# A change to a kernel

A Trainium2 kernel in Tile for eight cores. Each change is traced through the code before it is run; then its result is given, and at the end why.

## The inputs

From the reference program:

~~~python
D_MODEL = 1024
BATCH = 1
SEQ = 256
DEPTH = 2
N_MIXERS = 2
N_A_LAYERS = (DEPTH + 1) // 2
N_B_LAYERS = DEPTH // 2
D_FF = ((8 * D_MODEL // 3 + 127) // 128) * 128
CHUNK = 128
A_DIM = 2 * D_MODEL
A_HEADS = 8
A_HEAD_DIM = A_DIM // A_HEADS
POOL_WINDOWS = (2, 4, 8, 16)
B_GROUPS = len(POOL_WINDOWS)
B_DIM = D_MODEL
B_GROUP_DIM = B_DIM // B_GROUPS
EPS = 1e-6
kernel_name = "hybrid_sgu_pool_macaron"
_first_inputs = setup_float32
_narrow_inputs = setup_float32
_drawn_inputs = setup_float32
def setup_float32(seed: int = 0) -> dict:
    key = jax.random.key(0)
    ks = jax.random.split(key, 16)
    f32 = jnp.float32
    nrm = lambda k, shape, fan_in: jax.random.normal(k, shape, f32) * (fan_in ** -0.5)
    gain = lambda k, shape: 1.0 + 0.02 * jax.random.normal(k, shape, f32)
    return {
        "x": jax.random.normal(ks[0], (BATCH, SEQ, D_MODEL), f32),
        "ffn_norm": gain(ks[1], (DEPTH, 2, D_MODEL)),
        "ffn_w_in": nrm(ks[2], (DEPTH, 2, D_MODEL, 2 * D_FF), D_MODEL),
        "ffn_w_out": nrm(ks[3], (DEPTH, 2, D_FF, D_MODEL), D_FF),
        "mix_norm": gain(ks[4], (DEPTH, D_MODEL)),
        "a_w_in": nrm(ks[5], (N_A_LAYERS, D_MODEL, 2 * A_DIM), D_MODEL),
        "a_v_norm": gain(ks[6], (N_A_LAYERS, A_DIM)),
        "a_w_s": nrm(ks[7], (N_A_LAYERS, A_HEADS, CHUNK, CHUNK), CHUNK),
        "a_b_s": 1.0 + 0.02 * jax.random.normal(ks[8], (N_A_LAYERS, A_HEADS, CHUNK), f32),
        "a_w_out": nrm(ks[9], (N_A_LAYERS, A_DIM, D_MODEL), A_DIM),
        "b_w_in": nrm(ks[10], (N_B_LAYERS, D_MODEL, B_DIM), D_MODEL),
        "b_w_grp": nrm(ks[11], (N_B_LAYERS, B_GROUPS, B_GROUP_DIM, B_GROUP_DIM), B_GROUP_DIM),
        "b_scale": gain(ks[12], (N_B_LAYERS, B_DIM)),
        "b_w_out": nrm(ks[13], (N_B_LAYERS, B_DIM, D_MODEL), B_DIM),
        "final_norm": gain(ks[14], (D_MODEL,)),
    }
def setup_float32(seed=0):
    import zlib
    import numpy as np
    out = dict(_first_inputs(seed))
    spreads = {}
    factors = {'ffn_norm': 3.848,
     'mix_norm': 3.021,
     'a_v_norm': 7.393,
     'a_b_s': 5.636,
     'b_scale': 5.43,
     'final_norm': 2.873}
    for name, (base, spread) in spreads.items():
        noise = np.random.default_rng([zlib.crc32(name.encode()), seed]).standard_normal(out[name].shape)
        drawn = base * np.exp(spread * noise) if base else spread * noise
        out[name] = __import__('jax').numpy.asarray(drawn.astype(out[name].dtype))
    for name, factor in factors.items():
        out[name] = (out[name] * factor).astype(out[name].dtype)
    return out
def setup_float32(seed=0):
    out = dict(_narrow_inputs(seed))
    wider = {'a_v_norm': 4.45, 'a_b_s': 4.11, 'b_scale': 5.43, 'final_norm': 3.24}
    for name, times in wider.items():
        mean = out[name].mean()
        out[name] = (mean + times * (out[name] - mean)).astype(out[name].dtype)
    return out
def setup_float32(seed=0):
    import zlib
    import numpy as np
    out = dict(_drawn_inputs(seed))
    spreads = {}
    factors = {}
    for name, (base, spread) in spreads.items():
        noise = np.random.default_rng([zlib.crc32(name.encode()), seed]).standard_normal(out[name].shape)
        drawn = base * np.exp(spread * noise) if base else spread * noise
        out[name] = __import__('jax').numpy.asarray(drawn.astype(out[name].dtype))
    for name, factor in factors.items():
        out[name] = (out[name] * factor).astype(out[name].dtype)
    return out
def setup_inputs():
    return {k: jnp.asarray(v).astype(jnp.bfloat16) for k, v in setup_float32(0).items()}
~~~

## The kernel

This version passes the check below.

~~~python
import numpy as np
import ml_dtypes
from concourse import bass, mybir
BF = mybir.dt.bfloat16
F32 = mybir.dt.float32
I32 = mybir.dt.int32
ALU = mybir.AluOpType
ACTF = mybir.ActivationFunctionType
EPS = 1e-6
FF = 2816
FS = FF // 8
KT = 8
TOK = 128
TS = 16
C0, C1, C2 = 1.87634851, -1.2516003, 0.37525261
MANUAL = True
def input_shard_spec():
    allx = ("core_a", "core_b", "hbm")
    return {
        "ffn_w_out": (None, None, allx, None),
        "a_v_norm": (None, allx),
        "a_w_s": (None, allx, None, None),
        "a_b_s": (None, allx, None),
        "a_w_out": (None, allx, None),
        "b_w_in": (None, None, allx),
        "b_w_grp": (None, ("core_a", "core_b"), "hbm", None),
        "b_scale": (None, ("core_a", "core_b")),
        "b_w_out": (None, ("core_a", "core_b"), None),
    }
def _tables():
    ident = np.eye(128, dtype=np.float32)
    mask = np.triu(np.ones((128, 128), np.float32))
    ones = np.full((128, 128), 1.0 / 1024.0, np.float32)
    common = np.concatenate([ident, mask, ones], axis=1)
    tok = np.arange(128) // 8
    sel = (tok[:, None] == tok[None, :]).astype(np.float32) / 1024.0
    exact = np.concatenate([ident, sel], axis=1)
    bands = np.zeros((8, 128, 3, 128), np.float32)
    s = np.arange(128)[:, None]
    t = np.arange(128)[None, :]
    for r in range(8):
        w = (2, 4, 8, 16)[r // 2]
        cnt = np.minimum(t + 1, w).astype(np.float32)
        inb = ((s <= t) & (s > t - w)).astype(np.float32)
        bands[r, :, 0] = inb / cnt - ident
        bands[r, :, 1] = inb / w - ident
        bands[r, :, 2] = ((s - 128) > (t - w)).astype(np.float32) / w
    return common.astype(ml_dtypes.bfloat16), exact, bands.reshape(8 * 128, 384).astype(ml_dtypes.bfloat16)
def kernel(tc, ins, outs):
    nc = tc.nc
    out = outs[0]
    common_np, exact_np, bands_np = _tables()
    common_d = nc.inline_tensor(common_np, name="k_common")
    exact_d = nc.inline_tensor(exact_np, name="k_exact")
    bands_d = nc.inline_tensor(bands_np, name="k_bands")
    nc.scalar.preload_act_table_set("gelu_apprx_tanh_and_others")
    pid = nc.sync.partition_id()
    from contextlib import ExitStack
    with ExitStack() as es:
        pool = es.enter_context(tc.sbuf_pool(name="w", bufs=1))
        rot = es.enter_context(tc.sbuf_pool(name="rot", bufs=2))
        psum = es.enter_context(tc.psum_pool(name="ps", bufs=1))
        def pt(shape, tag, dt=F32):
            n = int(np.prod(shape[1:]))
            bank = 512 if dt == F32 else 1024
            t = psum.tile([128, bank], dt, name=tag, tag=tag, bufs={"mm": 3, "o": 2, "red": 1, "st": 1, "warm": 1}[tag])
            v = t[0:shape[0], 0:n]
            return v if len(shape) == 2 else v.rearrange("p (a b) -> p a b", b=shape[2])
        one1 = pool.tile([128, 128], BF, name="one1")
        nc.gpsimd.memset(one1[:], 1.0)
        bsp = pool.tile([128, 128], BF, name="bsp")
        nc.gpsimd.memset(bsp[:], 0.0)
        onef = pool.tile([128, 128], F32, name="onef")
        nc.gpsimd.memset(onef[:], 1.0)
        xr = [pool.tile([128, 1024], BF, name=f"xr{h}") for h in range(2)]
        nc.sync.dma_start(out=xr[0][:], in_=ins["x"][0, 0:128, :])
        common = pool.tile([128, 384], BF, name="common")
        nc.sync.dma_start(out=common[:], in_=common_d[:, :])
        ident, mask, ones = common[:, 0:128], common[:, 128:256], common[:, 256:384]
        vrow = pool.tile([50, 128], BF, name="vrow")
        nc.sync.dma_start(out=vrow[0:32], in_=ins["ffn_norm"][:, :, :].flatten().rearrange("(a b) -> a b", b=128))
        nc.sync.dma_start(out=vrow[32:48], in_=ins["mix_norm"][:, :].flatten().rearrange("(a b) -> a b", b=128))
        nc.sync.dma_start(out=vrow[48:50], in_=ins["b_scale"][:, :].flatten().rearrange("(a b) -> a b", b=128))
        pending = []
        def load(dst, src):
            pending.append((dst, src))
        def pump(n, gate=True):
            for i in range(min(n, len(pending))):
                dst, src = pending.pop(0)
                if gate and i == 0:
                    first = dst
                    while len(first.shape) > 2:
                        first = first[:, 0]
                    nc.gpsimd.memset(first[0:1, 0:2], 0.0)
                nc.sync.dma_start(out=dst, in_=src)
        def load_ffn(i, n, split):
            wi = pool.tile([128, KT, 2, FS], BF, name=f"wi{i}{n}")
            src = ins["ffn_w_in"][i, n].rearrange("(k p) (g c) -> p k g c", p=128, g=2)
            for k0 in range(0, KT, split):
                for g in range(2):
                    load(wi[:, k0:k0 + split, g], src[:, k0:k0 + split, g, bass.ds(pid * FS, FS)])
            wo = pool.tile([128, 3, 1024], BF, name=f"wo{i}{n}")
            so = ins["ffn_w_out"][i, n]
            for k in range(2):
                load(wo[:, k], so[k * 128:(k + 1) * 128, :])
            load(wo[0:96, 2], so[256:352, :])
            return wi, wo
        W = {}
        W[0] = load_ffn(0, 0, 2)
        pump(8, gate=False)
        nc.sync.dma_start(out=xr[1][:], in_=ins["x"][0, 128:256, :])
        xo = pool.tile([32, 1024], BF, name="xo")
        for h in range(2):
            load(xo[h * TS:(h + 1) * TS], ins["x"][0, bass.ds(pid * TS + h * 128, TS), :])
        awi = pool.tile([128, KT, 2, 256], BF, name="awi")
        src = ins["a_w_in"][0].rearrange("(k p) (g c) -> p k g c", p=128, g=2)
        for g in (1, 0):
            for k0 in range(0, KT, 4):
                load(awi[:, k0:k0 + 4, g], src[:, k0:k0 + 4, g, bass.ds(pid * 256, 256)])
        pump(9, gate=False)
        vn = pool.tile([128, 256], BF, name="vn")
        load(vn[:], ins["a_v_norm"][0].partition_broadcast(128))
        wsr = pool.tile([128, 128], BF, name="wsr")
        load(wsr[:], ins["a_w_s"][0, 0])
        load(bsp[0:1], ins["a_b_s"][0])
        awo = pool.tile([128, 2, 1024], BF, name="awo")
        for k in range(2):
            load(awo[:, k], ins["a_w_out"][0, k * 128:(k + 1) * 128, :])
        bwg = pool.tile([128, 256], BF, name="bwg")
        load(bwg[:], ins["b_w_grp"][0, 0])
        bwo = pool.tile([128, 2, 1024], BF, name="bwo")
        for k in range(2):
            load(bwo[:, k], ins["b_w_out"][0, k * 128:(k + 1) * 128, :])
        W[2] = load_ffn(0, 1, 2)
        W[3] = load_ffn(1, 0, 2)
        bwi = pool.tile([128, KT, 128], BF, name="bwi")
        for k0 in range(0, KT, 4):
            load(bwi[:, k0:k0 + 4], ins["b_w_in"][0, k0 * 128:(k0 + 4) * 128, :].rearrange("(k p) c -> p k c", p=128))
        band = pool.tile([128, 3, 128], BF, name="band")
        load(band[:].rearrange("p a b -> p (a b)"), bands_d[bass.ds(pid * 128, 128), :])
        exact = pool.tile([128, 256], F32, name="exact")
        load(exact[:], exact_d[:, :])
        identf, sel = exact[:, 0:128], exact[:, 128:256]
        W[5] = load_ffn(1, 1, 2)
        gfin = pool.tile([128, 128], BF, name="gfin")
        load(gfin[:], ins["final_norm"][:].rearrange("(k p) -> k p", p=128).unsqueeze(0).to_broadcast([TS, 8, 128]))
        DEFER = (2, 3, 5)
        rs = [pool.tile([128, 8, 128], BF, name=f"rs{i}") for i in range(12)]
        ag = [pool.tile([128, 8, 128], BF, name=f"ag{i}") for i in range(12)]
        sq_recv = [pool.tile([128, 8, 1], F32, name=f"sqr{i}") for i in range(2)]
        rcol = {(L, h): pool.tile([128, 1], F32, name=f"rc{L}{h}") for L in (1, 4) for h in range(2)}
        rbs = {(L, h): pool.tile([128, 8, TS], F32, name=f"rb{L}{h}") for L in DEFER for h in range(2)}
        cc = es.enter_context(tc.collective(
            replica_groups=[list(range(8))],
            shared_outs=[t[:] for t in rs + ag + sq_recv + list(rbs.values()) + list(rcol.values())],
            sems=36,
        ))
        sems = list(cc.sems)
        es.enter_context(tc.manual_schedule())
        def gather(dst, src, sem, pattern="R p f -> S p R f"):
            n = cc.remote_dma_broadcast_einops(dst, src, remote_sem=sem, repeat=pattern)
            cc.wait_inc(sem, n, acquire=[dst])
        def col_chain(p, scale, parts, done):
            m, y, b, c, d = (rot.tile([parts, 1], F32, name=f"cc{i}", tag=f"cc{i}_{parts}", bufs=3) for i in range(5))
            v = nc.vector
            return [
                lambda: v.tensor_scalar(m[:], p, scale, EPS, ALU.mult, ALU.add),
                lambda: v.tensor_scalar(y[:].bitcast(I32), m[:].bitcast(I32), -0.5, float(0x5F3759DF), ALU.mult, ALU.add),
                lambda: v.scalar_tensor_tensor(b[:], y[:], m[:], y[:], ALU.mult, ALU.mult),
                lambda: v.tensor_scalar(c[:], b[:], C2, C1, ALU.mult, ALU.add),
                lambda: v.tensor_scalar(d[:], c[:], b[:], C0, ALU.mult, ALU.add),
                lambda: done(d[:], y[:]),
            ]
        def times(dst, src):
            return lambda d, y: nc.vector.tensor_scalar(dst, src, d, y, ALU.mult, ALU.mult)
        def run(*lists):
            lists = [list(l) for l in lists]
            while any(lists):
                for l in lists:
                    if l:
                        l.pop(0)()
        def chain(p, eps_scale, shape, out_fn):
            m, y, a, b, c, d = (rot.tile(shape, F32, name=f"ch{i}", tag=f"ch{i}_{shape[1]}") for i in range(6))
            v = nc.vector
            return [
                lambda: v.tensor_scalar(m[:], p, eps_scale, EPS, ALU.mult, ALU.add),
                lambda: v.tensor_scalar(y[:].bitcast(I32), m[:].bitcast(I32), -0.5, float(0x5F3759DF), ALU.mult, ALU.add),
                lambda: v.tensor_tensor(a[:], y[:], y[:], ALU.mult),
                lambda: v.tensor_tensor(b[:], a[:], m[:], ALU.mult),
                lambda: v.tensor_scalar(c[:], b[:], C2, C1, ALU.mult, ALU.add),
                lambda: v.tensor_tensor(d[:], c[:], b[:], ALU.mult),
                lambda: out_fn(y, d),
            ]
        pw = pt([128, 128], "warm")
        def warm(n):
            for _ in range(n):
                nc.tensor.matmul(pw, one1[:], one1[:], start=True, stop=True)
        warm(24)
        psv = pt([128, 50], "st", BF)
        nc.tensor.transpose(psv, vrow[:], ident[0:50, 0:50])
        vec = pool.tile([128, 50], F32, name="vec")
        nc.vector.tensor_copy(vec[:], psv)
        def gvec(i):
            return vec[:, i * 8:(i + 1) * 8]
        GAIN = {0: gvec(0), 2: gvec(1), 3: gvec(2), 5: gvec(3), 1: gvec(4), 4: gvec(5)}
        hT, rb, st = {}, {}, {}
        xres = [None, None]
        def stream_in(h):
            t = pool.tile([128, 8, 128], BF, name=f"h0{h}")
            junk = rot.tile([128, 1024], BF, name="junk", tag="junk")
            ss = rot.tile([128, 1], F32, name="ss", tag="ss")
            for lo, hi, tag in ((0, 3, "o"), (3, 6, "o"), (6, 8, "red")):
                ps = pt([128, hi - lo, 128], tag, BF)
                for k in range(lo, hi):
                    nc.tensor.transpose(ps[:, k - lo], xr[h][:, k * 128:(k + 1) * 128], ident)
                if hi < 8:
                    nc.vector.tensor_tensor(t[:, lo:hi], ps, GAIN[0][:, lo:hi].unsqueeze(2).to_broadcast([128, hi - lo, 128]), ALU.mult)
                else:
                    for k in range(lo, hi):
                        nc.scalar.activation(t[:, k], ps[:, k - lo], ACTF.Copy, scale=GAIN[0][:, k:k + 1])
            nc.scalar.activation(junk[:], xr[h][:], ACTF.Square, accum_out=ss[:])
            st[f"ss{h}"] = ss
            hT[0, h] = lambda k: t[:, k]
        def row_rstd(key, col, diag_now=True):
            diag = rot.tile([128, 128], F32, name="diag", tag="diag")
            def mm():
                p = pt([128, 128], "st")
                nc.tensor.matmul(p, onef[:], diag[:], start=True, stop=True)
                r = pool.tile([128, 128], F32, name=f"rbd{key[0]}{key[1]}")
                nc.scalar.copy(r[:], p)
                rb[key] = r[:]
            if col is None:
                return times(diag[:], ident), mm
            nc.vector.tensor_scalar(diag[:], ident, col, None, ALU.mult)
            return mm
        def stream_rstd(h):
            done, mm = row_rstd((0, h), None)
            return col_chain(st[f"ss{h}"][:], 1.0 / 1024.0, 128, done), mm
        def own_rows():
            pso = pt([128, 8, 32], "red", BF)
            for k in range(KT):
                nc.tensor.transpose(pso[:, k], xo[:, k * 128:(k + 1) * 128], ident[0:32, 0:32])
            for h in range(2):
                t = rot.tile([128, TS, 8], F32, name=f"xres{h}", tag=f"xres{h}", bufs=2)
                nc.vector.tensor_copy(t[:].rearrange("p t k -> p k t"), pso[:, :, h * TS:(h + 1) * TS])
                xres[h] = t
        def prep_spatial():
            psw = pt([128, 128], "red", BF)
            nc.tensor.transpose(psw, wsr[:], ident)
            wsT = pool.tile([128, 128], BF, name="wsT")
            nc.vector.tensor_tensor(wsT[:], psw, mask, ALU.mult)
            st["wsT"] = wsT
        def prep_pool_weights():
            psg = pt([128, 2, 128], "red", BF)
            for k in range(2):
                nc.tensor.transpose(psg[:, k], bwg[:, k * 128:(k + 1) * 128], ident)
            gT = pool.tile([128, 2, 128], BF, name="gT")
            for k in range(2):
                nc.vector.tensor_scalar(gT[:, k], psg[:, k], vec[:, 48 + k:49 + k], None, ALU.mult)
            w2 = pool.tile([128, 1024], BF, name="w2")
            for b in range(2):
                po = pt([128, 512], "mm")
                for k in range(2):
                    nc.tensor.matmul(po, gT[:, k], bwo[:, k, b * 512:(b + 1) * 512], start=k == 0, stop=k == 1)
                nc.scalar.copy(w2[:, b * 512:(b + 1) * 512], po)
            st["w2"] = w2
        def out_parts(idx, n_k, lhs, rhs):
            box = {}
            def head(k):
                if "p" not in box:
                    box["p"] = [pt([128, 4, TOK], "o") for _ in range(2)]
                for mt in range(8):
                    nc.tensor.matmul(box["p"][mt // 4][:, mt % 4], lhs(k, mt), rhs(k), start=k == 0 and mt % 4 == 0, stop=False)
            def last(b):
                if "p" not in box:
                    box["p"] = [pt([128, 4, TOK], "o") for _ in range(2)]
                if b == 0:
                    box["send"] = rot.tile([128, 8, TS, 8], BF, name="send", tag="send")
                k = n_k - 1
                p, send = box["p"][b], box["send"]
                for m in range(4):
                    nc.tensor.matmul(p[:, m], lhs(k, b * 4 + m), rhs(k), start=k == 0 and m == 0, stop=m == 3)
                sv = send[:].rearrange("p s t m -> p m (s t)")[:, b * 4:b * 4 + 4]
                if b == 0:
                    nc.vector.tensor_copy(sv, p)
                else:
                    nc.scalar.copy(sv, p)
                    n = cc.remote_dma_broadcast_einops(
                        rs[idx][:], send[:].rearrange("p s t m -> p s (t m)"), remote_sem=sems[2 * idx],
                        rearrange="R p S f -> S p R f")
                    cc.wait_inc(sems[2 * idx], n, acquire=[rs[idx][:]])
                    pump(3)
            return head, last
        def hand_over(L, h):
            t = ag[2 * L + h]
            hT[L + 1, h] = lambda k: t[:].rearrange("p r (t k) -> p (r t) k", k=8)[:, :, k]
        def red(L, h, sq_act=True):
            if L == 5:
                return red_final(h)
            idx = 2 * L + h
            p = pt([128, TS, 8], "red")
            for r in range(8):
                nc.tensor.matmul(p.rearrange("p t k -> p (t k)"), ident, rs[idx][:, r], start=r == 0, stop=r == 7)
            xn = rot.tile([128, TS, 8], F32, name=f"xres{h}", tag=f"xres{h}", bufs=2)
            scale = 1.0 if L in (1, 4) else 0.25
            nc.vector.scalar_tensor_tensor(xn[:], p, scale, xres[h][:], ALU.mult, ALU.add)
            xres[h] = xn
            gain = GAIN[L + 1].unsqueeze(1).to_broadcast([128, TS, 8])
            sq = rot.tile([128, TS, 8], BF, name="sq", tag="sq")
            if sq_act:
                nc.scalar.activation(sq[:], xn[:], ACTF.Square)
            hs = rot.tile([128, TS, 8], BF, name="hs", tag="hs")
            nc.vector.tensor_tensor(hs[:], xn[:], gain, ALU.mult)
            gather(ag[idx][:], hs[:].rearrange("p t k -> p (t k)"), sems[2 * idx + 1])
            hand_over(L, h)
            pump(2)
            if not sq_act:
                nc.vector.tensor_tensor(sq[:], xn[:], xn[:], ALU.mult)
            if L == 4:
                pf = pt([128, 128], "red")
                nc.tensor.transpose(pf, xn[:].rearrange("p t k -> p (t k)"), identf)
                xf = pool.tile([128, 128], F32, name=f"xf{h}")
                nc.scalar.copy(xf[:], pf)
                st[f"xf{h}"] = xf
            def stat_row():
                p = pt([128, TS], "st")
                for k in range(KT):
                    nc.tensor.matmul(p, ones, sq[:, :, k], start=k == 0, stop=k == KT - 1)
                def spread(y, d):
                    r = rot.tile([128, TS], F32, name="rown", tag="rown")
                    nc.vector.scalar_tensor_tensor(r[:], d[:], C0, y[:], ALU.add, ALU.mult)
                    t = rbs[L + 1, h]
                    gather(t[:], r[:], sems[26 + 2 * DEFER.index(L + 1) + h])
                    rb[L + 1, h] = t[:].rearrange("p r t -> p (r t)")
                return chain(p, 1.0, [128, TS], spread)
            def stat_col():
                p = pt([TS, 1], "st")
                for k in range(KT):
                    nc.tensor.matmul(p, sq[:, :, k], ones[:, 0:1], start=k == 0, stop=k == KT - 1)
                def spread(d, y):
                    r = rot.tile([TS, 1], F32, name="rcown", tag="rcown")
                    nc.vector.tensor_tensor(r[:], d, y, ALU.mult)
                    gather(rcol[L + 1, h][:], r[:], sems[32 + 2 * (1, 4).index(L + 1) + h], "R t f -> S (R t) f")
                return col_chain(p, 1.0, TS, spread)
            return stat_row if (L + 1) in DEFER else stat_col
        def red_final(h):
            p = pt([128, 128], "red")
            for r in range(8):
                nc.tensor.matmul(p, rs[10 + h][:, r], ident, start=r == 0, stop=r == 7)
            xn = rot.tile([128, 128], F32, name="xnf", tag="xnf")
            nc.vector.scalar_tensor_tensor(xn[:], p, 0.25, st[f"xf{h}"][:], ALU.mult, ALU.add)
            junk = rot.tile([128, 128], F32, name="junkf", tag="junkf")
            q = rot.tile([128, 1], F32, name="qf", tag="qf")
            nc.scalar.activation(junk[:], xn[:], ACTF.Square, accum_out=q[:])
            xg = rot.tile([128, 128], F32, name="xgf", tag="xgf")
            nc.gpsimd.tensor_tensor(xg[:], xn[:], gfin[:], ALU.mult)
            def stat_mm():
                p = pt([128, 1], "st")
                nc.tensor.matmul(p, sel, q[:], start=True, stop=True)
                def finish(d, y):
                    o = rot.tile([128, 128], BF, name="of", tag="of")
                    nc.vector.tensor_scalar(o[:], xg[:], d, y, ALU.mult, ALU.mult)
                    gather(ag[10 + h][:], o[:], sems[2 * (10 + h) + 1])
                    nc.sync.dma_start(
                        out=out[0, h * 128:(h + 1) * 128, :].rearrange("(r t) (k p) -> (t k) r p", t=TS, p=128), in_=ag[10 + h][:])
                return col_chain(p, 1.0, 128, finish)
            return stat_mm
        def ffn_step(L, h, prev):
            wi, wo = W[L]
            hk = hT[L, h]
            acts = [None] * 3
            ms = [128, 128, 96]
            box, zs = {}, {}
            def z(j):
                m = ms[j]
                r = rb[L, h][0:m].unsqueeze(1).to_broadcast([m, 2, TOK])
                zt = rot.tile([128, 2, TOK], F32, name="z", tag="z", bufs=4)
                nc.vector.tensor_tensor(zt[0:m], box[j][0:m], r, ALU.mult)
                s = rot.tile([128, TOK], F32, name="silu", tag="silu", bufs=4)
                nc.scalar.activation(s[0:m], zt[0:m, 0], ACTF.Tanh, scale=0.5)
                zs[j] = zt, s
            def s1(j):
                m = ms[j]
                zt, s = zs[j]
                nc.vector.scalar_tensor_tensor(s[0:m], s[0:m], 1.0, zt[0:m, 0], ALU.add, ALU.mult)
            def s2(j):
                m = ms[j]
                zt, s = zs[j]
                a = rot.tile([128, TOK], BF, name="act", tag="act", bufs=6)
                nc.vector.tensor_tensor(a[0:m], s[0:m], zt[0:m, 1], ALU.mult)
                acts[j] = a
            def grp(j, g):
                m = ms[j]
                if g == 0:
                    box[j] = pt([128, 2, TOK], "mm")
                p = box[j]
                for k in range(KT):
                    nc.tensor.matmul(p[0:m, g], wi[:, k, g, j * 128:j * 128 + m], hk(k), start=g == 0 and k == 0, stop=g == 1 and k == KT - 1)
            def all_k():
                for j in range(3):
                    box[j] = pt([128, 2, TOK], "mm")
                for k in range(KT):
                    if k == 7:
                        rstd_mm[0]()
                    for g in range(2):
                        for j in range(3):
                            m = ms[j]
                            nc.tensor.matmul(box[j][0:m, g], wi[:, k, g, j * 128:j * 128 + m], hk(k), start=g == 0 and k == 0, stop=g == 1 and k == KT - 1)
            second = out_parts(2 * L + h, 3, lambda k, mt: wo[0:ms[k], k, mt * 128:(mt + 1) * 128], lambda k: acts[k][0:ms[k]])
            if (L, h) == (0, 0):
                all_k()
                z(0), z(1)
                yield
                s1(0), s2(0), z(2), s1(1), s2(1), s1(2), s2(2)
                yield
                second[0](0)
                second[0](1)
                second[1](0)
                second[1](1)
                return
            if (L, h) == (0, 1):
                grp(0, 0), grp(0, 1)
                rstd_mm[1]()
                z(0), s1(0), s2(0)
                yield
                grp(1, 0), grp(1, 1)
                z(1), s1(1), s2(1)
                grp(2, 0), grp(2, 1)
                z(2)
                second[0](0)
                stat = red(0, 0)
                second[0](1)
                s1(2), s2(2)
                run(stat())
                second[1](0)
                second[1](1)
                return
            stat = ops = None
            grp(0, 0)
            grp(0, 1)
            z(0)
            grp(1, 0)
            s1(0), s2(0)
            grp(1, 1)
            z(1)
            grp(2, 0)
            stat = red(*prev)
            grp(2, 1)
            z(2)
            s1(1), s2(1)
            second[0](0)
            ops = stat()
            second[0](1)
            for f in ops[:2]:
                f()
            s1(2)
            for f in ops[2:3]:
                f()
            s2(2)
            for f in ops[3:]:
                f()
            second[1](0)
            second[1](1)
            yield
        def sgu_parts(h):
            hk = hT[1, h]
            box = {}
            def v():
                box["v"] = p = pt([128, 256], "mm")
                for k in range(KT):
                    nc.tensor.matmul(p, hk(k), awi[:, k, 1], start=k == 0, stop=k == KT - 1)
            def v_act():
                gv = rot.tile([128, 256], F32, name="gv", tag="gv")
                nc.scalar.activation(gv[:], box["v"], ACTF.Gelu_apprx_tanh, scale=rcol[1, h][:])
                junk = rot.tile([128, 256], F32, name="junkv", tag="junkv")
                ss = rot.tile([128, 1], F32, name="ssv", tag="ssv")
                nc.scalar.activation(junk[:], gv[:], ACTF.Square, accum_out=ss[:])
                gather(sq_recv[h][:], ss[:], sems[24 + h])
                gg = rot.tile([128, 256], BF, name="gg", tag="gg")
                nc.gpsimd.tensor_tensor(gg[:], gv[:], vn[:], ALU.mult)
                box["gg"] = gg
            def u():
                box["u"] = p = pt([128, 2, TOK], "mm")
                for m in range(2):
                    for k in range(KT):
                        nc.tensor.matmul(p[:, m], awi[:, k, 0, m * 128:(m + 1) * 128], hk(k), start=m == 0 and k == 0, stop=m == 1 and k == KT - 1)
            def u_act():
                z = rot.tile([128, 2, TOK], F32, name="uz", tag="uz")
                nc.vector.tensor_tensor(z[:], box["u"], rb[1, h].unsqueeze(1).to_broadcast([128, 2, TOK]), ALU.mult)
                uT = rot.tile([128, 2, TOK], F32, name="uT", tag="uT")
                nc.scalar.activation(uT[:], z[:], ACTF.Gelu_apprx_tanh)
                box["uT"] = uT
            def gate_chain():
                s1 = rot.tile([128, 1], F32, name="s1", tag="s1")
                box["wr"] = wr = rot.tile([128, 128], BF, name="wr", tag="wr")
                return [lambda: nc.vector.reduce_sum(s1[:], sq_recv[h][:, :, 0], axis=mybir.AxisListType.X)] + col_chain(
                    s1[:], 1.0 / 2048.0, 128, times(wr[:], st["wsT"][:]))
            def gate_bias():
                box["g"] = p = pt([128, 2, TOK], "mm")
                for m in range(2):
                    nc.tensor.matmul(p[:, m], one1[:], bsp[:], start=m == 0, stop=False)
            def gate():
                p = box["g"]
                a = rot.tile([128, 2, TOK], BF, name="acta", tag="acta")
                for m in range(2):
                    nc.tensor.matmul(p[:, m], box["gg"][:, m * 128:(m + 1) * 128], box["wr"][:], start=False, stop=m == 1)
                nc.vector.tensor_tensor(a[:], box["uT"][:], p, ALU.mult)
                box["a"] = a
            head, last = out_parts(
                2 + h, 2, lambda k, mt: awo[:, k, mt * 128:(mt + 1) * 128], lambda k: box["a"][:, k])
            def second():
                head(0)
                last(0)
                last(1)
            return v, v_act, u, u_act, gate_chain, gate_bias, gate, second
        def sgu_layer():
            v, v_act, u, u_act, gate_chain, gate_bias, gate, second = sgu_parts(0)
            v()
            stat = red(0, 1, sq_act=False)
            mm = row_rstd((1, 0), rcol[1, 0][:])
            v_act()
            u()
            ops = stat()
            mm()
            gate_bias()
            run(ops[:-1])
            ops[-1]()
            u_act()
            gates = gate_chain()
            v1, v_act1, u1, u_act1, gate_chain1, gate_bias1, gate1, second1 = sgu_parts(1)
            run(gates)
            v1()
            gate()
            second()
            pump(3)
            mm = row_rstd((1, 1), rcol[1, 1][:])
            v_act1()
            u1()
            mm()
            u_act1()
            prep_pool_weights()
            run(gate_chain1())
            stat = red(1, 0)
            gate_bias1()
            gate1()
            ops = stat()
            second1()
            run(ops)
        def pool_parts(h):
            hk = hT[4, h]
            box = {}
            def pm():
                box["p"] = p = pt([128, 128], "mm")
                for k in range(KT):
                    nc.tensor.matmul(p, hk(k), bwi[:, k], start=k == 0, stop=k == KT - 1)
            def scaled():
                pS = pool.tile([128, 128], BF, name=f"pS{h}")
                nc.vector.tensor_scalar(pS[:], box["p"], rcol[4, h][:], None, ALU.mult)
                st[f"pS{h}"] = pS
            def mix():
                p = pt([128, 128], "mm")
                if h == 0:
                    nc.tensor.matmul(p, st["pS0"][:], band[:, 0], start=True, stop=True)
                else:
                    nc.tensor.matmul(p, st["pS0"][:], band[:, 2], start=True, stop=False)
                    nc.tensor.matmul(p, st["pS1"][:], band[:, 1], start=False, stop=True)
                a = rot.tile([128, 128], BF, name="pmix", tag="pmix")
                nc.vector.tensor_copy(a[:], p)
                box["a"] = a
            head, last = out_parts(
                8 + h, 1, lambda k, mt: st["w2"][:, mt * 128:(mt + 1) * 128], lambda k: box["a"][:])
            return pm, scaled, mix, last
        def pool_layer():
            pm, scaled, mix, last = pool_parts(0)
            pm()
            stat = red(3, 1)
            scaled()
            ops = stat()
            mix()
            run(ops[:2])
            last(0)
            last(1)
            run(ops[2:])
            pm, scaled, mix, last = pool_parts(1)
            pm()
            stat = red(4, 0)
            scaled()
            mix()
            ops = stat()
            last(0)
            last(1)
            run(ops)
        rstd_mm = [None, None]
        stream_in(0)
        ops, rstd_mm[0] = stream_rstd(0)
        run(ops)
        first = ffn_step(0, 0, None)
        next(first)
        stream_in(1)
        next(first)
        ops, rstd_mm[1] = stream_rstd(1)
        run(ops)
        second = ffn_step(0, 1, (0, 0))
        next(second)
        for _ in first:
            pass
        own_rows()
        prep_spatial()
        for _ in second:
            pass
        sgu_layer()
        prev = (1, 1)
        for L in (2, 3):
            for h in range(2):
                for _ in ffn_step(L, h, prev):
                    pass
                prev = (L, h)
        pool_layer()
        prev = (4, 1)
        for h in range(2):
            for _ in ffn_step(5, h, prev):
                pass
            prev = (5, h)
        warm(24)
        run(red(*prev)())
~~~

## The check

Each version is built for the chip and then run in the instruction-level simulator with its race detector on. The run must end, and the outputs must be finite and agree with the reference within bounds. A version can fail by a data race, a semaphore race, a deadlock, NaN or inf, wrong values, a read of memory that it has not written, or a refusal by the build. The simulator fills memory that was never written with NaN and refuses most reads of bytes that still belong to an earlier tile. Tile gives a tile its slot at its first write; tiles of one tag take their slots in the order in which the code first writes them, while other ready work may be reordered; a deadlock over slots is found when the kernel is built.

## Change 1, to the kernel above

~~~diff
--- before.py
+++ after.py
@@ -53,8 +53,6 @@
     common_d = nc.inline_tensor(common_np, name="k_common")
     exact_d = nc.inline_tensor(exact_np, name="k_exact")
     bands_d = nc.inline_tensor(bands_np, name="k_bands")
-    nc.scalar.preload_act_table_set("gelu_apprx_tanh_and_others")
-    pid = nc.sync.partition_id()
     from contextlib import ExitStack
     with ExitStack() as es:
         pool = es.enter_context(tc.sbuf_pool(name="w", bufs=1))
@@ -75,12 +73,13 @@
         xr = [pool.tile([128, 1024], BF, name=f"xr{h}") for h in range(2)]
         nc.sync.dma_start(out=xr[0][:], in_=ins["x"][0, 0:128, :])
         common = pool.tile([128, 384], BF, name="common")
-        nc.sync.dma_start(out=common[:], in_=common_d[:, :])
+        nc.scalar.dma_start(out=common[:], in_=common_d[:, :])
         ident, mask, ones = common[:, 0:128], common[:, 128:256], common[:, 256:384]
-        vrow = pool.tile([50, 128], BF, name="vrow")
-        nc.sync.dma_start(out=vrow[0:32], in_=ins["ffn_norm"][:, :, :].flatten().rearrange("(a b) -> a b", b=128))
-        nc.sync.dma_start(out=vrow[32:48], in_=ins["mix_norm"][:, :].flatten().rearrange("(a b) -> a b", b=128))
-        nc.sync.dma_start(out=vrow[48:50], in_=ins["b_scale"][:, :].flatten().rearrange("(a b) -> a b", b=128))
+        vrow = pool.tile([32, 128], BF, name="vrow")
+        nc.scalar.dma_start(out=vrow[:], in_=ins["ffn_norm"][:, :, :].flatten().rearrange("(a b) -> a b", b=128))
+        nc.scalar.preload_act_table_set("gelu_apprx_tanh_and_others")
+        vrow2 = pool.tile([18, 128], BF, name="vrow2")
+        pid = nc.sync.partition_id()
         pending = []
         def load(dst, src):
             pending.append((dst, src))
@@ -107,8 +106,11 @@
             return wi, wo
         W = {}
         W[0] = load_ffn(0, 0, 2)
-        pump(8, gate=False)
-        nc.sync.dma_start(out=xr[1][:], in_=ins["x"][0, 128:256, :])
+        pump(5, gate=False)
+        nc.scalar.dma_start(out=xr[1][:], in_=ins["x"][0, 128:256, :])
+        pump(6, gate=False)
+        nc.scalar.dma_start(out=vrow2[0:16], in_=ins["mix_norm"][:, :].flatten().rearrange("(a b) -> a b", b=128))
+        nc.scalar.dma_start(out=vrow2[16:18], in_=ins["b_scale"][:, :].flatten().rearrange("(a b) -> a b", b=128))
         xo = pool.tile([32, 1024], BF, name="xo")
         for h in range(2):
             load(xo[h * TS:(h + 1) * TS], ins["x"][0, bass.ds(pid * TS + h * 128, TS), :])
@@ -117,7 +119,7 @@
         for g in (1, 0):
             for k0 in range(0, KT, 4):
                 load(awi[:, k0:k0 + 4, g], src[:, k0:k0 + 4, g, bass.ds(pid * 256, 256)])
-        pump(9, gate=False)
+        pump(6, gate=False)
         vn = pool.tile([128, 256], BF, name="vn")
         load(vn[:], ins["a_v_norm"][0].partition_broadcast(128))
         wsr = pool.tile([128, 128], BF, name="wsr")
@@ -146,19 +148,20 @@
         load(gfin[:], ins["final_norm"][:].rearrange("(k p) -> k p", p=128).unsqueeze(0).to_broadcast([TS, 8, 128]))
         DEFER = (2, 3, 5)
         rs = [pool.tile([128, 8, 128], BF, name=f"rs{i}") for i in range(12)]
-        ag = [pool.tile([128, 8, 128], BF, name=f"ag{i}") for i in range(12)]
+        ag = [pool.tile([128, 8, 128], BF, name=f"ag{i}") for i in range(10)]
+        fin = [pool.tile([64, 8, 256], BF, name=f"fin{h}") for h in range(2)]
         sq_recv = [pool.tile([128, 8, 1], F32, name=f"sqr{i}") for i in range(2)]
         rcol = {(L, h): pool.tile([128, 1], F32, name=f"rc{L}{h}") for L in (1, 4) for h in range(2)}
         rbs = {(L, h): pool.tile([128, 8, TS], F32, name=f"rb{L}{h}") for L in DEFER for h in range(2)}
         cc = es.enter_context(tc.collective(
             replica_groups=[list(range(8))],
-            shared_outs=[t[:] for t in rs + ag + sq_recv + list(rbs.values()) + list(rcol.values())],
+            shared_outs=[t[:] for t in rs + ag + fin + sq_recv + list(rbs.values()) + list(rcol.values())],
             sems=36,
         ))
         sems = list(cc.sems)
         es.enter_context(tc.manual_schedule())
-        def gather(dst, src, sem, pattern="R p f -> S p R f"):
-            n = cc.remote_dma_broadcast_einops(dst, src, remote_sem=sem, repeat=pattern)
+        def gather(dst, src, sem, pattern="R p f -> S p R f", sizes=None):
+            n = cc.remote_dma_broadcast_einops(dst, src, remote_sem=sem, repeat=pattern, sizes=sizes)
             cc.wait_inc(sem, n, acquire=[dst])
         def col_chain(p, scale, parts, done):
             m, y, b, c, d = (rot.tile([parts, 1], F32, name=f"cc{i}", tag=f"cc{i}_{parts}", bufs=3) for i in range(5))
@@ -196,10 +199,12 @@
             for _ in range(n):
                 nc.tensor.matmul(pw, one1[:], one1[:], start=True, stop=True)
         warm(24)
-        psv = pt([128, 50], "st", BF)
-        nc.tensor.transpose(psv, vrow[:], ident[0:50, 0:50])
         vec = pool.tile([128, 50], F32, name="vec")
-        nc.vector.tensor_copy(vec[:], psv)
+        def gains(lo, hi, src):
+            psv = pt([128, hi - lo], "st", BF)
+            nc.tensor.transpose(psv, src, ident[0:hi - lo, 0:hi - lo])
+            nc.vector.tensor_copy(vec[:, lo:hi], psv)
+        gains(0, 32, vrow[:])
         def gvec(i):
             return vec[:, i * 8:(i + 1) * 8]
         GAIN = {0: gvec(0), 2: gvec(1), 3: gvec(2), 5: gvec(3), 1: gvec(4), 4: gvec(5)}
@@ -290,13 +295,16 @@
                         rearrange="R p S f -> S p R f")
                     cc.wait_inc(sems[2 * idx], n, acquire=[rs[idx][:]])
                     pump(3)
+                    if idx == 11:
+                        nc.gpsimd.tensor_copy(fin[0][0:1, 0, 0:2], fin[0][0:1, 0, 0:2])
+                        store(0)
             return head, last
         def hand_over(L, h):
             t = ag[2 * L + h]
             hT[L + 1, h] = lambda k: t[:].rearrange("p r (t k) -> p (r t) k", k=8)[:, :, k]
-        def red(L, h, sq_act=True):
+        def red(L, h, sq_act=True, between=None):
             if L == 5:
-                return red_final(h)
+                return red_final(h, between)
             idx = 2 * L + h
             p = pt([128, TS, 8], "red")
             for r in range(8):
@@ -309,6 +317,8 @@
             sq = rot.tile([128, TS, 8], BF, name="sq", tag="sq")
             if sq_act:
                 nc.scalar.activation(sq[:], xn[:], ACTF.Square)
+            if between:
+                between()
             hs = rot.tile([128, TS, 8], BF, name="hs", tag="hs")
             nc.vector.tensor_tensor(hs[:], xn[:], gain, ALU.mult)
             gather(ag[idx][:], hs[:].rearrange("p t k -> p (t k)"), sems[2 * idx + 1])
@@ -343,12 +353,17 @@
                     gather(rcol[L + 1, h][:], r[:], sems[32 + 2 * (1, 4).index(L + 1) + h], "R t f -> S (R t) f")
                 return col_chain(p, 1.0, TS, spread)
             return stat_row if (L + 1) in DEFER else stat_col
-        def red_final(h):
+        def store(h):
+            nc.sync.dma_start(
+                out=out[0, h * 128:(h + 1) * 128, :].rearrange("(r t) (k p) -> (t k) r p", t=TS, p=256), in_=fin[h][:])
+        def red_final(h, between=None):
             p = pt([128, 128], "red")
             for r in range(8):
                 nc.tensor.matmul(p, rs[10 + h][:, r], ident, start=r == 0, stop=r == 7)
             xn = rot.tile([128, 128], F32, name="xnf", tag="xnf")
             nc.vector.scalar_tensor_tensor(xn[:], p, 0.25, st[f"xf{h}"][:], ALU.mult, ALU.add)
+            if between:
+                between()
             junk = rot.tile([128, 128], F32, name="junkf", tag="junkf")
             q = rot.tile([128, 1], F32, name="qf", tag="qf")
             nc.scalar.activation(junk[:], xn[:], ACTF.Square, accum_out=q[:])
@@ -357,12 +372,13 @@
             def stat_mm():
                 p = pt([128, 1], "st")
                 nc.tensor.matmul(p, sel, q[:], start=True, stop=True)
+                box = fin[h]
                 def finish(d, y):
                     o = rot.tile([128, 128], BF, name="of", tag="of")
                     nc.vector.tensor_scalar(o[:], xg[:], d, y, ALU.mult, ALU.mult)
-                    gather(ag[10 + h][:], o[:], sems[2 * (10 + h) + 1])
-                    nc.sync.dma_start(
-                        out=out[0, h * 128:(h + 1) * 128, :].rearrange("(r t) (k p) -> (t k) r p", t=TS, p=128), in_=ag[10 + h][:])
+                    gather(box[:], o[:], sems[2 * (10 + h) + 1], "R (t j) p -> S t R (j p)", {"j": 2})
+                    if h == 1:
+                        store(1)
                 return col_chain(p, 1.0, 128, finish)
             return stat_mm
         def ffn_step(L, h, prev):
@@ -389,17 +405,36 @@
                 a = rot.tile([128, TOK], BF, name="act", tag="act", bufs=6)
                 nc.vector.tensor_tensor(a[0:m], s[0:m], zt[0:m, 1], ALU.mult)
                 acts[j] = a
+            def zg2():
+                m = ms[2]
+                zt = rot.tile([128, TOK], F32, name="zg", tag="zg")
+                nc.vector.tensor_tensor(zt[0:m], box[2][0:m, 0], rb[L, h][0:m], ALU.mult)
+                s = rot.tile([128, TOK], F32, name="silu", tag="silu", bufs=4)
+                nc.scalar.activation(s[0:m], zt[0:m], ACTF.Tanh, scale=0.5)
+                zs[2] = zt[:].unsqueeze(1), s
+            def sr2():
+                m = ms[2]
+                s = zs[2][1]
+                nc.vector.tensor_tensor(s[0:m], s[0:m], rb[L, h][0:m], ALU.mult)
+            def a2():
+                m = ms[2]
+                a = rot.tile([128, TOK], BF, name="act", tag="act", bufs=6)
+                nc.vector.tensor_tensor(a[0:m], zs[2][1][0:m], box[2][0:m, 1], ALU.mult)
+                acts[2] = a
             def grp(j, g):
                 m = ms[j]
                 if g == 0:
                     box[j] = pt([128, 2, TOK], "mm")
                 p = box[j]
                 for k in range(KT):
-                    nc.tensor.matmul(p[0:m, g], wi[:, k, g, j * 128:j * 128 + m], hk(k), start=g == 0 and k == 0, stop=g == 1 and k == KT - 1)
+                    nc.tensor.matmul(p[0:m, g], wi[:, k, g, j * 128:j * 128 + m], hk(k), start=k == 0, stop=k == KT - 1)
             def all_k():
                 for j in range(3):
                     box[j] = pt([128, 2, TOK], "mm")
                 for k in range(KT):
+                    if k == 4:
+                        stream_in(1)
+                        stream_rstd_start(1)
                     if k == 7:
                         rstd_mm[0]()
                     for g in range(2):
@@ -409,9 +444,7 @@
             second = out_parts(2 * L + h, 3, lambda k, mt: wo[0:ms[k], k, mt * 128:(mt + 1) * 128], lambda k: acts[k][0:ms[k]])
             if (L, h) == (0, 0):
                 all_k()
-                z(0), z(1)
-                yield
-                s1(0), s2(0), z(2), s1(1), s2(1), s1(2), s2(2)
+                z(0), z(1), s1(0), z(2), s2(0), s1(1), s1(2), s2(1), s2(2)
                 yield
                 second[0](0)
                 second[0](1)
@@ -420,22 +453,24 @@
                 return
             if (L, h) == (0, 1):
                 grp(0, 0), grp(0, 1)
+                yield
                 rstd_mm[1]()
-                z(0), s1(0), s2(0)
-                yield
+                z(0)
                 grp(1, 0), grp(1, 1)
-                z(1), s1(1), s2(1)
-                grp(2, 0), grp(2, 1)
-                z(2)
+                z(1), s1(0), s2(0)
+                grp(2, 0)
+                zg2()
+                grp(2, 1)
+                s1(1), s1(2), sr2(), s2(1), a2()
                 second[0](0)
                 stat = red(0, 0)
                 second[0](1)
-                s1(2), s2(2)
-                run(stat())
+                ops = stat()
+                run(ops[:2])
                 second[1](0)
                 second[1](1)
+                run(ops[2:])
                 return
-            stat = ops = None
             grp(0, 0)
             grp(0, 1)
             z(0)
@@ -444,23 +479,21 @@
             grp(1, 1)
             z(1)
             grp(2, 0)
-            stat = red(*prev)
+            zg2()
+            stat = red(*prev, between=lambda: s1(1))
+            s1(2), s2(1), sr2()
             grp(2, 1)
-            z(2)
-            s1(1), s2(1)
+            a2()
             second[0](0)
             ops = stat()
             second[0](1)
-            for f in ops[:2]:
-                f()
-            s1(2)
-            for f in ops[2:3]:
-                f()
-            s2(2)
-            for f in ops[3:]:
-                f()
+            n = 3 if len(ops) == 7 else 2
+            run(ops[:n])
             second[1](0)
+            tail = len(ops) if prev[0] == 5 else len(ops) - 2
+            run(ops[n:tail])
             second[1](1)
+            run(ops[tail:])
             yield
         def sgu_parts(h):
             hk = hT[1, h]
@@ -476,9 +509,12 @@
                 ss = rot.tile([128, 1], F32, name="ssv", tag="ssv")
                 nc.scalar.activation(junk[:], gv[:], ACTF.Square, accum_out=ss[:])
                 gather(sq_recv[h][:], ss[:], sems[24 + h])
-                gg = rot.tile([128, 256], BF, name="gg", tag="gg")
-                nc.gpsimd.tensor_tensor(gg[:], gv[:], vn[:], ALU.mult)
-                box["gg"] = gg
+                box["gv"] = gv
+            def gg():
+                g = rot.tile([128, 256], BF, name="gg", tag="gg")
+                nc.vector.tensor_tensor(g[:], box["gv"][:], vn[:], ALU.mult)
+                box["gg"] = g
+            v.gg = gg
             def u():
                 box["u"] = p = pt([128, 2, TOK], "mm")
                 for m in range(2):
@@ -516,36 +552,36 @@
         def sgu_layer():
             v, v_act, u, u_act, gate_chain, gate_bias, gate, second = sgu_parts(0)
             v()
-            stat = red(0, 1, sq_act=False)
             mm = row_rstd((1, 0), rcol[1, 0][:])
             v_act()
+            stat = red(0, 1, sq_act=False, between=v.gg)
             u()
             ops = stat()
             mm()
             gate_bias()
-            run(ops[:-1])
-            ops[-1]()
+            gates = gate_chain()
+            run(gates, ops)
             u_act()
-            gates = gate_chain()
             v1, v_act1, u1, u_act1, gate_chain1, gate_bias1, gate1, second1 = sgu_parts(1)
-            run(gates)
+            gate()
             v1()
-            gate()
             second()
             pump(3)
             mm = row_rstd((1, 1), rcol[1, 1][:])
             v_act1()
+            v1.gg()
             u1()
             mm()
             u_act1()
             prep_pool_weights()
+            gate_bias1()
             run(gate_chain1())
             stat = red(1, 0)
-            gate_bias1()
             gate1()
             ops = stat()
+            run(ops[:4])
             second1()
-            run(ops)
+            run(ops[4:])
         def pool_parts(h):
             hk = hT[4, h]
             box = {}
@@ -573,35 +609,33 @@
         def pool_layer():
             pm, scaled, mix, last = pool_parts(0)
             pm()
-            stat = red(3, 1)
             scaled()
-            ops = stat()
             mix()
-            run(ops[:2])
             last(0)
             last(1)
-            run(ops[2:])
+            stat = red(3, 1)
+            run(stat())
             pm, scaled, mix, last = pool_parts(1)
             pm()
             stat = red(4, 0)
             scaled()
             mix()
             ops = stat()
+            run(ops[:3])
             last(0)
             last(1)
+            run(ops[3:])
+        rstd_mm = [None, None]
+        def stream_rstd_start(h):
+            ops, rstd_mm[h] = stream_rstd(h)
             run(ops)
-        rstd_mm = [None, None]
         stream_in(0)
-        ops, rstd_mm[0] = stream_rstd(0)
-        run(ops)
+        stream_rstd_start(0)
         first = ffn_step(0, 0, None)
         next(first)
-        stream_in(1)
-        next(first)
-        ops, rstd_mm[1] = stream_rstd(1)
-        run(ops)
         second = ffn_step(0, 1, (0, 0))
         next(second)
+        gains(32, 50, vrow2[:])
         for _ in first:
             pass
         own_rows()
~~~

### Trace

1. Hunks in order.
 - Start-up: `preload_act_table_set` and `pid` move down; `common`, `xr[1]` and the gain rows load from `nc.scalar`; `vrow` splits into [32,128] and `vrow2` [18,128]; pump counts become 5, 6, 6.
 - `ag` shrinks to 10 tiles, `fin` [64,8,256] x2 joins `shared_outs`, `gather` takes `sizes`.
 - `gains` fills `vec` in two parts through PSUM tag `st`.
 - `last` with `idx == 11` adds a gpsimd copy and `store(0)`.
 - `red` and `red_final` gain `between`; the final gather uses a new pattern.
 - The third FFN block uses `zg2`, `sr2`, `a2` and tag `zg`; `grp` changes start/stop; `all_k` hosts `stream_in(1)`.
 - `ffn_step`, `sgu_layer`, `pool_layer` and the main sequence are reordered; `gg` moves to VectorE.

2. Do the early loads still all exist? `load_ffn(0, 0, 2)` queues 4·2 + 3 = 11; pump(5) and pump(6) drain 11. Then 2 for `xo` and 4 for `awi` make 6, drained by pump(6). `pid` is assigned before `load_ffn` first uses it. Nothing is missing.

3. Are later loads emitted before their readers? Remaining queue: vn, wsr, bsp, awo x2, bwg, bwo x2 (8), W2 (to 19), W3 (to 30), bwi (32), band (33), exact (34), W5 (45), gfin (46). Step (0,0) pumps 3, so wsr precedes `prep_spatial`. Step (0,1) pumps 2 + 3 = 8, so awo, bwg and bwo are in. SGU pumps 2, 3, 3, 2, 3 to reach 21, covering W2. Each FFN step adds 5: 26, 31 (W3 needs 30 before step (3,0)), 36, 41. The pool layer needs 33 and later exact at 34. Its new order pumps 3 then 2, reaching 46 before layer 5. Every reader has its load.

4. Is `vec` read before it is written? `gains(0, 32, vrow[:])` precedes `stream_in(0)`, which reads columns 0:8. `gains(32, 50, vrow2[:])` follows `next(second)`, which stops after `grp(0, 0), grp(0, 1)`. The first reader of columns 32:40 is `red(0, 0)` in the rest of `second`. Rows 0:16 hold mix_norm (2·1024/128), rows 16:18 the 256-long b_scale shard. Columns 48 and 49 therefore keep their meaning.

5. Does `stream_in(1)` inside `all_k` disturb the open sums? The sums hold the three `mm` banks. The transposes go to `o`, `o` and `red`, and a two-byte transpose clears bits only in its own bank. At k=7 `rstd_mm[0]` takes `st`, freed once VectorE copies the gains. `diag` has two slots: the first waits for that matmul, the second is written by chain 1. VectorE's chain 1 waits only on ACT's Square of `xr[1]`, not on k=7. No circle of waits, and `hT[0, 1]` exists before `ffn_step(0, 1, ...)` starts.

6. `grp` now starts with `start=k == 0` for both g in one bank. Does the second start destroy the first half? At g=1, k=0 the bank's bits clear; the Trainium skill's PSUM page says `first_mm` clears bits over the zero region, not data. The g=0 half already had its k=7 matmul, and nothing adds to it again. Only two groups open at once would lose a sum, and these run one after the other. `all_k`, whose groups interleave, retains `start=g == 0 and k == 0`; its first g=1 write finds clear bits and overwrites. Both forms give right sums.

7. `zg2` reads `box[2][0:m, 0]` before `grp(2, 1)` writes the same bank. That is a collision if unordered. The read and the later write are in one tile, and Tile serializes two engines in one bank of a tensor, so the matmul waits. `a2` follows `grp(2, 1)` and has one PSUM input, which VectorE allows.

8. Arithmetic of block 2: `zt` = p0·r, s = tanh(zt/2), `s1(2)` gives (s+1)·zt with `zt[:].unsqueeze(1)` indexed `[0:m, 0]`, `sr2` multiplies by r, `a2` by p1. Formerly (s+1)·z0·(p1·r). Equal. `sr2` and `s1(2)` precede `a2` in both callers, and `acts[2]` exists before `last(0)`.

9. Chain slices in the general step: a row chain has 7 entries, n=3, tail=5, so entries 0–2, 3–4, 5–6 run. A column chain has 6, n=2, tail=4, or 6 when `prev[0] == 5`. All entries run once, and `rb` or `rcol` is set before the next step. In (0,1), `ops[:2]` and `ops[2:]` cover all six.

10. SGU. `v_act` sets `box["gv"]` before `between=v.gg`. `stat()` writes the only `st` slot, then `mm()` wants it before `ops[0]` has been issued. Can this lock? The PE waits for VectorE's `ops[0]`; in `run(gates, ops)` that follows `gates[0]`, a `reduce_sum` over `sq_recv[0]`. Its data come from every core's gather in `v_act`, issued before `mm` and depending only on `v` and `rcol[1, 0]`. Nothing there needs the blocked matmul, so the wait ends. `u_act` comes after `mm` sets `rb[1, 0]`, and `gate` has gg, wr and uT.

11. `mm` slots in SGU: v, u, g, v1, u1, po, po, g1. By the time v1 is written, v has been read; u1 takes u after `u_act`; po takes g after `gate`; po takes v1; g1 takes u1 after `u_act1`. With readers issued before each reuse, three slots suffice.

12. Pool layer: `scaled` for half 0 reads `rcol[4, 0]`, produced by `red(3, 0)` in step (3,1). `red(3, 1)` with its whole chain now precedes `pool_parts(1)`, so `hT[4, 1]` and `rcol[4, 1]` exist. `red(4, 0)` follows the sends of `rs[8]`.

13. Final layout: source partition q = t·8 + k goes to partition q//2, column (q%2)·128 + p. That is t·4 + k//2 and d = (k//2)·256 + (k%2)·128 + p. `store` uses t=16, p=256, so (t k) with four k: the same map. The DMA page warns against a non-leading dim stepping partitions; `j` is such a dim at the source. How the helper splits this transfer is not printed, so this remains an exposure. Count n comes from the same call.

14. `store(0)`: in step (5,1) `tail` is 6, so `finish` traces the gather into `fin[0]` before `last(1)` with idx 11. The gpsimd copy reads and writes `fin[0][0:1, 0, 0:2]` in SBUF, after `acquire=[dst]`; the store reads it after the copy. Every core has sent its part before blocking there, since the gather precedes the copy. `store(1)` follows its own gather.

15. `ag` indices: `red` uses 2L+h up to 9, and `red_final` uses only `fin`. Space grows by about 4 KiB for `fin` and 1 KiB for `zg`, less elsewhere; small.

16. Weighing: no fault found on the printed lines. The riskiest access is the partition-splitting gather into `fin`, closed on layout by `"(r t) (k p) -> (t k) r p", t=TS, p=256` and on order by `cc.wait_inc(sem, n, acquire=[dst])`; its lowering is the main doubt. The forecast is a pass.

Verdict before the run: it passes the check (chance of passing: 83 in 100).

### Result

The version passed the check.

## Why change 1 passed

A near version read memory that it had not written, or went out of bounds:

~~~text
concourse.bass_interp.WorkerFailure: Worker process crashed during simulation: 1 (exit code 1), 2 (exit code 1), 3 (exit code 1), 4 (exit code 1), 5 (exit code 1), 6 (exit code 1), 7 (exit code 1), 8 (exit code 1)
Worker 1 raised RuntimeError: Attempt to read data for sbuf tensor fin0_181 (id: 55) accessed memory that's uninitialized
(The other workers' errors are in this exception's `raised`, and on stderr.)
~~~

From that version to this one:

~~~diff
--- before.py
+++ after.py
@@ -491,7 +491,8 @@
             run(ops[:n])
             second[1](0)
-            run(ops[n:-2])
+            tail = len(ops) if prev[0] == 5 else len(ops) - 2
+            run(ops[n:tail])
             second[1](1)
-            run(ops[-2:])
+            run(ops[tail:])
             yield
         def sgu_parts(h):
~~~

The place most easily broken is the early read of `fin[0]`. `last(1)` with `idx == 11` issues `nc.gpsimd.tensor_copy(fin[0][0:1, 0, 0:2], fin[0][0:1, 0, 0:2])` and `store(0)`. The bytes come from `finish`, run by the last of the six `col_chain` entries that the `stat_mm` of `red_final(0)` returns; it calls `gather(box[:], o[:], ...)`.

Only step (5,1) has `prev[0] == 5`. There `n` is 2 and `tail = len(ops) if prev[0] == 5 else len(ops) - 2` gives 6. `run(ops[n:tail])` therefore issues entries 2 to 5, the gather and its `cc.wait_inc(sem, n, acquire=[dst])` among them, before `second[1](1)`.

The near version ran `ops[n:-2]`, entries 2 and 3, then `second[1](1)`, then `ops[-2:]`. The copy and the store stood ahead of the gather, and all eight workers crashed; worker 1 named `fin0_181` as uninitialized. The message names no reader; the Pool copy is the likely one.

The rule is a settled fact on the collective: `wait_inc` executes nothing by default and makes this core's later accesses of the acquired buffer wait. A read issued earlier is not covered. What a chip would do with either version is not run.

The trace in hindsight. The forecast was right. Step 14 decided it, on step 9's slices: "`tail` is 6", so the gather precedes `last(1)`.

Step 3's "Step (0,1) pumps 2 + 3 = 8" is false as written: that step pumps 5, and 8 is the running total with the earlier 3.

Step 5's "waits only on ACT's Square" is too narrow: chain 1 also stands behind VectorE's two `tensor_tensor` reads of the PE transposes issued at k=4. No circle follows.

Step 13 rested on the unprinted lowering of the gather; the pass settles its values in the simulator, not on a chip. Step 16 ranked that gather riskiest, while the near version shows the order of `finish` and `store(0)` was the narrow spot.

To carry over. When a chain of closures is split around a call that reads a gathered buffer, count the entries for that very step and check that the one holding the gather and its `wait_inc` is issued before the reader.
